# A change to a kernel

A Trainium2 kernel in Tile. Each change is traced through the code before it is run; then its result is given, and at the end why.

## The inputs

From the reference program:

~~~python
D_MODEL = 1024
BATCH = 1
SEQ = 512
DEPTH = 1
HEAD_DIM = 64
BRANCH_W = D_MODEL // 4
N_HEADS_BR = BRANCH_W // HEAD_DIM
N_ATTN_HEADS = 2 * N_HEADS_BR
MOBA_BLOCK = 256
MOBA_TOPK = 3
MOBA_QCHUNK = 128
S5_GROUP = 16
S5_GROUPS = BRANCH_W // S5_GROUP
S5_STATE = 64
HGRN_CHUNK = 64
DIL_PAIRS = ((128, 1), (512, 4), (2048, 16))
DIL_BLOCK = 128
REL_BUCKETS = 32
REL_MAX_DIST = 2048
ALPHA = (2 * DEPTH) ** 0.25
BETA = (8 * DEPTH) ** -0.25
N_IN_SLOTS = 10
IN_COLS = N_IN_SLOTS * BRANCH_W + D_MODEL
LN_EPS = 1e-5
RMS_EPS = 1e-6
NEG = -1e30
kernel_name = 'hymba_moba_s5_hgrn2_dilated_deepnorm'
_first_inputs = setup_inputs
_narrow_inputs = setup_inputs
~~~

The reference program's inputs, by name, type and shape:

~~~text
x: float32 [1, 512, 1024]
w_in: float32 [1, 1024, 3584]
rel_bias: float32 [32, 8]
s5_a_re: float32 [1, 16, 64]
s5_a_im: float32 [1, 16, 64]
s5_log_dt: float32 [1, 16]
s5_b_re: float32 [1, 16, 64, 16]
s5_b_im: float32 [1, 16, 64, 16]
s5_c_re: float32 [1, 16, 16, 64]
s5_c_im: float32 [1, 16, 16, 64]
s5_d: float32 [1, 256]
s5_glu_w: float32 [1, 256, 256]
s5_glu_b: float32 [1, 256]
hgrn_lower: float32 [1, 256]
branch_gain: float32 [1, 1024]
w_out: float32 [1, 1024, 1024]
ln_g: float32 [1, 1024]
ln_b: float32 [1, 1024]
~~~

## The kernel

This version passes the check below. Parts that the changes do not touch are left out, as marked.

~~~python
import math
from contextlib import ExitStack
import numpy as np
import concourse.bass as bass
import concourse.tile as tile
from concourse import mybir
from concourse.masks import make_identity
from concourse._compat import with_exitstack
F32 = mybir.dt.float32
F32R = mybir.dt.float32r
I32 = mybir.dt.int32
AF = mybir.ActivationFunctionType
OP = mybir.AluOpType
PSUM = bass.MemoryType.PSUM
S = 512
D = 1024
NK = 8
W = 256
ALPHA = 2.0 ** 0.25
BIG = 1e30
RMS_EPS = 1e-6
LN_EPS = 1e-5
NBIG = 18
NW = 4
SEQ = "us S qc S S ic H H ka S H H qa S H H kd S H qd S H H va S H vd"
HP = 4000
GROUPS = ["fc", "us", "qc", "ic", "ka", "qa", "kd", "qd", "va", "vd", "g0", "g1", "g2", "g3"]
@with_exitstack
def build(ctx: ExitStack, tc: tile.TileContext, xT, xN, w_in, w_out, ln_g, ln_b,
          relc, consts, s5bc, out):
    nc = tc.nc
    V, A, G, T, Q = nc.vector, nc.scalar, nc.gpsimd, nc.tensor, nc.sync
    cp = ctx.enter_context(tc.tile_pool(name="cp", bufs=1))
    wp = ctx.enter_context(tc.tile_pool(name="wp", bufs=NW))
    xp = ctx.enter_context(tc.tile_pool(name="xp", bufs=8))
    bp = ctx.enter_context(tc.tile_pool(name="bp", bufs=NBIG))
    sp = ctx.enter_context(tc.tile_pool(name="sp", bufs=2))
    ap = ctx.enter_context(tc.tile_pool(name="ap", bufs=3))
    dp = ctx.enter_context(tc.tile_pool(name="dp", bufs=1, space=bass.MemoryType.DRAM))
    pp = ctx.enter_context(tc.tile_pool(name="pp", bufs=2, space=PSUM))
    def big(shape, nm, dt=F32):
        return bp.tile(shape, dt, tag="big", name=nm)
    def ps(nm, tag, shape=(128, 512)):
        return pp.tile(list(shape), F32, tag=tag, name=nm)
# ... lines 45 to 47 left out
    def load_x(k):
        kk, u = k // 2, k % 2
        raw = xraw[kk]
        if u == 0:
            xh.append(xp.tile([128, 2, S], F32R, tag="xs", name=f"xh{kk}"))
            xl.append(xp.tile([128, 2, S], F32R, tag="xs", name=f"xl{kk}"))
        h, l = xh[kk], xl[kk]
        Q.dma_start(raw[:, u], xT[:, k, :])
        A.activation(h[:, u], raw[:, u], AF.Copy)
        V.tensor_tensor(l[:, u], raw[:, u], h[:, u].bitcast(F32), OP.subtract)
    def load_w(g, half):
        with tc.high_priority(offset=HP - 200 if g else 0):
            raw = wp.tile([128, 4, W], F32, tag="raw", name=f"wr{g}_{half}", bufs=3)
            Q.dma_start(raw, w_in[g, half])
            h = wp.tile([128, 4, W], F32R, tag="wh", name=f"wh{g}_{half}")
            l = wp.tile([128, 4, W], F32R, tag="wl", name=f"wl{g}_{half}")
            G.tensor_scalar(h, raw, 1.0, 0.0, OP.mult, OP.add)
            V.tensor_tensor(l, raw, h.bitcast(F32), OP.subtract)
        return h, l
    def xs(lst, k, a=0, b=S):
        return lst[k // 2][:, k % 2, a:b]
    def proj_cm(name, evac, ws=None, k_outer=False):
        g = GROUPS.index(name)
        if ws is None:
            ws = [load_w(g, 0), load_w(g, 1)]
        po = [None, None]
        order = [(k, ct) for k in range(NK) for ct in range(2)] if k_outer else \
                [(k, ct) for ct in range(2) for k in range(NK)]
        for k, ct in order:
            if k == 0:
                po[ct] = ps(f"pj_{name}{ct}", "pj")
            wh, wl = ws[k // 4]
            c = slice(ct * 128, ct * 128 + 128)
            T.matmul(po[ct], wh[:, k % 4, c], xs(xh, k), start=(k == 0), stop=False)
            T.matmul(po[ct], wh[:, k % 4, c], xs(xl, k), start=False, stop=False)
            T.matmul(po[ct], wl[:, k % 4, c], xs(xh, k), start=False, stop=(k == NK - 1))
            if k == NK - 1:
                with tc.high_priority(offset=HP):
                    evac(ct, po[ct])
    def proj_tm(name, evac):
        g = GROUPS.index(name)
        ws = [load_w(g, 0), load_w(g, 1)]
        for tp in range(2):
            po = ps(f"pj_{name}{tp}", "pj", (128, 2, W))
            for t2 in range(2):
                a = (2 * tp + t2) * 128
                for k in range(NK):
                    wh, wl = ws[k // 4]
                    T.matmul(po[:, t2], xs(xh, k, a, a + 128), wh[:, k % 4], start=(k == 0), stop=False)
                    T.matmul(po[:, t2], xs(xh, k, a, a + 128), wl[:, k % 4], start=False, stop=False)
                    T.matmul(po[:, t2], xs(xl, k, a, a + 128), wh[:, k % 4], start=False, stop=(k == NK - 1))
            with tc.high_priority(offset=HP):
                evac(tp, po)
    w0 = [[wp.tile([128, 4, W], dt, tag=tg, name=f"{tg}0_{hf}", bufs=nb) for hf in range(2)]
          for dt, tg, nb in ((F32, "raw", 3), (F32R, "wh", NW), (F32R, "wl", NW))]
    with tc.high_priority(offset=HP):
        for k in range(NK):
            load_x(k)
            raw, h, l = (t[k // 4][:, k % 4] for t in w0)
            Q.dma_start(raw, w_in[0, k // 4, :, k % 4])
            G.tensor_scalar(h, raw, 1.0, 0.0, OP.mult, OP.add)
            V.tensor_tensor(l, raw, h.bitcast(F32), OP.subtract)
    ws_0 = [(w0[1][hf], w0[2][hf]) for hf in range(2)]
    ident = cp.tile([128, 128], F32, name="ident")
    make_identity(nc, ident)
    cst = cp.tile([128, 748], F32, name="cst")
    A.dma_start(cst, consts)
    s5t, d5, glb, low, gn = (cst[:, a:b] for a, b in ((0, 24), (24, 32), (32, 34), (34, 36), (36, 44)))
    glw = cst[:, 44:556].rearrange("p (k c) -> p k c", k=2)
    msk = cst[:, 556:748].bitcast(I32).rearrange("p (l c) -> p l c", l=6)
    relct = big([34, 648], "relct")
    A.dma_start(relct, relc)
    relt = relct[:, 640:648]
    bc = big([128, 4, 8, 32], "bc")
    A.dma_start(bc, s5bc.rearrange("p (a j c) -> p a j c", a=4, j=8))
    lbt = cp.tile([128, 6], F32, name="lbt")
    G.tensor_tensor(lbt[:, 0:2], low, low, OP.subtract)
    A.activation(lbt[:, 2:4], lbt[:, 0:2], AF.Exp)
    rc = cp.tile([128, 2], F32, name="rc")
    V.reciprocal(rc, lbt[:, 2:4])
    G.tensor_tensor(lbt[:, 2:4], lbt[:, 2:4], rc, OP.mult)
    G.tensor_tensor(lbt[:, 4:6], lbt[:, 2:4], lbt[:, 2:4], OP.subtract)
    oml = cp.tile([128, 2], F32, name="oml")
    G.tensor_scalar(oml, lbt[:, 4:6], -1.0, 1.0, OP.mult, OP.add)
    lb = lbt[:, 4:6]
    TB = [big([128, 2, S], f"TB{i}") for i in range(4)]
    NCP = 64
    scr = dp.tile([8, NCP, 640], F32, name="scr")
    def bias_scr():
        bsb = big([8, 640], "bsb")
        for a, n in ((0, 512), (512, 128)):
            pb = ps(f"pb{a}", "sm")
            T.matmul(pb[0:8, 0:n], relt, relct[:, a:a + n], start=True, stop=True)
            V.tensor_copy(bsb[:, a:a + n], pb[0:8, 0:n])
        A.dma_start(scr, bsb.unsqueeze(1).to_broadcast([8, NCP, 640]))
    def load_tb():
        for i in range(4):
            for ph in range(128 // NCP):
                src = bass.AP(scr.tensor, 127 - NCP * ph + 2 * i * NCP * 640, [[639, NCP], [NCP * 640, 2], [1, 512]])
                Q.dma_start(TB[i][NCP * ph:NCP * ph + NCP], src)
    def cmul(eng, o_r, o_i, ar, ai, br, bi, shape, nm):
        t = [sp.tile(list(shape), F32, tag=f"cm{len(shape)}_{i}", name=f"{nm}{i}", bufs=1) for i in range(4)]
        eng.tensor_tensor(t[0], ar, br, OP.mult)
        eng.tensor_tensor(t[1], ai, bi, OP.mult)
        eng.tensor_tensor(t[2], ar, bi, OP.mult)
        eng.tensor_tensor(t[3], ai, br, OP.mult)
        eng.tensor_tensor(o_r, t[0], t[1], OP.subtract)
        eng.tensor_tensor(o_i, t[2], t[3], OP.add)
    MAGIC = 12582912.0
    def exp_small(o, x, kf, r, nm):
        LO = -87.3
# ... lines 159 to 167 left out
        ki = cp.tile([128, 8], I32, name=f"ki{nm}")
# ... lines 169 to 173 left out
    U4 = big([128, 8, 128], "U4")
    def evac_us(ct, po):
        pv = po.rearrange("p (n s) -> p s n", s=4)
        for s in range(4):
            for q in range(4):
                o, i_ = U4[32 * s:32 * s + 32, 4 * ct + q], pv[32 * q:32 * q + 32, s]
                A.activation(o, i_, AF.Copy)
    def s5_gen():
        t = cp.tile([128, 56, 8], F32, name="s5s")
        cnt = [0]
        def sl():
            cnt[0] += 1
            return t[:, cnt[0] - 1]
# ... lines 187 to 198 left out
        c1 = 6.28125
        c2 = 0.0019350051879882812
# ... lines 201 to 205 left out
        sn, hf, cs = sl(), sl(), sl()
        A.activation(sn, r, AF.Sin)
        A.activation(hf, r, AF.Sin, scale=0.5)
# ... lines 209 to 240 left out
        def bcst(v):
            return v.unsqueeze(2).to_broadcast([128, 8, 32])
# ... lines 243 to 248 left out
        nci = sp.tile([128, 8, 32], F32, tag="nci", name="nci", bufs=1)
# ... lines 250 to 252 left out
        for wv, wtt, nm in ((wv_r, wt_r, "r"), (wv_i, wt_i, "i")):
            for hf_ in range(2):
                pt = ps(f"wvt{nm}{hf_}", "sm", (128, 4, 128))
# ... lines 256 to 261 left out
        for hf in range(2):
            for ri, (wv, cc) in enumerate(((wv_r, bc[:, 2]), (wv_i, nci))):
                for jj in range(4):
                    T.matmul(pk[32 * jj:32 * jj + 32, hf], cc[:, 4 * hf + jj],
                             wv[:, 4 * hf + jj].rearrange("p s c -> p (s c)"), start=(ri == 0), stop=(ri == 1),
                             tile_position=(0, 32 * jj))
        kk_ = sp.tile([128, 2, 128], F32, tag="kk", name="kk_", bufs=1)
        A.activation(kk_, pk, AF.Copy)
        pk2 = ps("pk2", "sm", (128, 2, 4, 32))
        for hf in range(2):
            T.transpose(pk2[:, hf].rearrange("p a c -> p (a c)"), kk_[:, hf], ident)
        A.activation(fir[:, :, 3], pk2.rearrange("p h a c -> p (h a) c"), AF.Copy)
        dd = sp.tile([128, 8, 32], F32, tag="dd", name="dd", bufs=1)
        V.tensor_tensor(dd[96:128], ident[96:128, 96:128].unsqueeze(1).to_broadcast([32, 8, 32]),
                        d5[96:128].unsqueeze(2).to_broadcast([32, 8, 32]), OP.mult)
        V.tensor_tensor(fir[96:128, :, 3], fir[96:128, :, 3], dd[96:128], OP.add)
        for t_ in (2, 1, 0):
            for s in range(t_ + 1):
                src = 3 - t_ + s
                A.activation(fir[32 * s:32 * s + 32, :, t_], fir[32 * src:32 * src + 32, :, 3], AF.Copy)
        yield
        tr, ti = big([128, 8, 128], "tr"), big([128, 8, 128], "ti")
# ... lines 284 to 287 left out
        while m < 128:
            br = er.unsqueeze(2).to_broadcast([128, 8, m])
            bi = ei.unsqueeze(2).to_broadcast([128, 8, m])
            tq = big([128, 2, 8, 64], f"tb{m}")
            t4 = [tq[:, i, :, 0:m] for i in range(2)]
            x_r, x_i = tr[:, :, 0:m], ti[:, :, 0:m]
            o_r, o_i = tr[:, :, m:2 * m], ti[:, :, m:2 * m]
# ... lines 295 to 297 left out
            V.tensor_tensor(t4[1], x_i, br, OP.mult)
            V.tensor_tensor(o_r, o_r, t4[0], OP.subtract)
            V.tensor_tensor(o_i, o_i, t4[1], OP.add)
            if 2 * m < 128:
# ... lines 302 to 307 left out
        ta, tb = big([128, 8, 128], "s5ta"), big([128, 8, 128], "s5tb")
        for hf in range(2):
            js = slice(4 * hf, 4 * hf + 4)
            pr, pi = ps(f"vr{hf}", "sm", (128, 4, 128)), ps(f"vi{hf}", "sm", (128, 4, 128))
# ... lines 312 to 331 left out
        for t_ in range(4):
            pr, pi = pw[t_ + 1]
            tt = [sp.tile([128, 8, 32], F32, tag=f"cm3_{i}", name=f"cw{t_}{i}", bufs=1) for i in range(4)]
# ... lines 335 to 342 left out
        for hf in range(2):
            po = ps(f"y4{hf}", "sm", (128, 4, 128))
# ... lines 345 to 356 left out
        for ct in range(2):
            po = ps(f"glu{ct}", "sm", (128, 4, 128))
# ... lines 359 to 363 left out
            pt = ps(f"ybt{tp}", "sm", (128, 2, 2, 128))
# ... lines 365 to 371 left out
    fc = big([128, 2, S], "fc")
    kc = big([128, 2, S], "kc")
    qc = big([128, 2, S], "qc")
    ic = big([128, 4, W], "ic")
    def evac_fc(ct, po):
        A.activation(fc[:, ct], po, AF.Sigmoid)
        V.tensor_scalar(fc[:, ct], fc[:, ct], oml[:, ct:ct + 1], lb[:, ct:ct + 1], OP.mult, OP.add)
        V.tensor_scalar(kc[:, ct], fc[:, ct], -1.0, 1.0, OP.mult, OP.add)
    def evac_qc(ct, po):
        A.activation(qc[:, ct], po, AF.Silu)
    def evac_ic(tp, po):
        A.activation(ic[:, 2 * tp:2 * tp + 2], po, AF.Copy)
    def hgrn_gen():
        st = [big([128, 2, 4, 64], f"st{h}") for h in range(2)]
        def fr(t, m):
            return t.rearrange("p a (n h m) -> p (a n) h m", h=2, m=m)
        def scores(li, m):
            pss = [ps(f"hs{li}_{h}", ("sc", "pt")[h], (128, 2, 4, 64)) for h in range(2)]
            for a in range(2):
                for c2 in range(4):
                    for h, cpar in ((0, 0), (1, 1), (0, 1), (1, 0)):
                        c = 2 * c2 + cpar
                        o = pss[h][64 * cpar:64 * cpar + 64, a, c2]
                        l = kc[64 * h:64 * h + 64, a, 64 * c:64 * c + 64]
                        r = qc[64 * h:64 * h + 64, a, 64 * c:64 * c + 64]
                        if m:
                            o = o.rearrange("p (n h m) -> p h n m", h=2, m=m)[:, 1]
                            r = r.rearrange("p (n h m) -> p h n m", h=2, m=m)[:, 1]
                        T.matmul(o, l, r, start=True, stop=True)
            return pss
        pss = scores(0, 0)
        for h in range(2):
            idb = ident[0:64, 0:64].unsqueeze(1).to_broadcast([64, 8, 64])
            idc = ident[64:128, 64:128].unsqueeze(1).to_broadcast([64, 8, 64])
            for q, im in ((0, idb), (1, idc)):
                sl = slice(64 * q, 64 * q + 64)
                V.tensor_tensor(st[h][sl].rearrange("p a c t -> p (a c) t"),
                                pss[h][sl].rearrange("p a c t -> p (a c) t"), im, OP.mult)
        V.tensor_tensor(qc, qc, fc, OP.mult)
        tot = fc
        yield
        for li, m in enumerate((1, 2, 4, 8, 16, 32)):
            pss = scores(li + 1, m)
            for h in range(2):
                d = "p a c (n h m) -> p (a c) h n m"
                dst = st[h].rearrange(d, h=2, m=m)[:, :, 1]
                src = pss[h].rearrange(d, h=2, m=m)[:, :, 1]
                mm = msk[:, li].rearrange("p (n m) -> p n m", m=m).unsqueeze(1).to_broadcast([128, 8, 32 // m, m])
                V.copy_predicated(dst, mm, src)
            nb = S * 2 // (2 * m)
            tv = tot.rearrange("p a (n h) -> p (a n) h", h=2)
            qv, kv = fr(qc, m), fr(kc, m)
            V.tensor_tensor(qv[:, :, 1], qv[:, :, 1], tv[:, :, 0:1].to_broadcast([128, nb, m]), OP.mult)
            V.tensor_tensor(kv[:, :, 0], kv[:, :, 0], tv[:, :, 1:2].to_broadcast([128, nb, m]), OP.mult)
            nt = sp.tile([128, 2, S // (2 * m)], F32, tag=f"tot{m}", name=f"tot{m}", bufs=1)
            V.tensor_tensor(nt.rearrange("p a n -> p (a n)"), tv[:, :, 0], tv[:, :, 1], OP.mult)
            tot = nt
            yield
        kt = fc.rearrange("p a (c t) -> p a c t", c=4)
        for a in range(2):
            pt = ps(f"kt{a}", "pt", (128, 4, 128))
            for t4 in range(4):
                T.transpose(pt[:, t4], kc[:, a, 128 * t4:128 * t4 + 128], ident)
            A.activation(kt[:, a], pt, AF.Copy)
        yield
        hs = [None] * 8
        hst = [big([128, 4, 2, 128], f"hst{i}") for i in range(2)]
        for c2 in range(4):
            pu = [ps(f"pu{c2}_{q}", ("sc", "pt")[q], (128, 2, 128)) for q in range(2)]
            for a in range(2):
                for q in range(2):
# ... lines 443 to 459 left out
        for t_ in hst:
            G.memset(t_[0:64, :, :, 64:128], 0.0)
            G.memset(t_[64:128, :, :, 0:64], 0.0)
        for tp in range(2):
            po = ps(f"ho{tp}", "sm", (128, 2, W))
            for t2 in range(2):
                c2 = 2 * tp + t2
                for a in range(2):
# ... lines 468 to 474 left out
                    for h in range(2):
                        for q in range(2):
                            c = 2 * c2 + q
                            rq = slice(64 * q, 64 * q + 64)
                            col = slice(128 * a + 64 * h, 128 * a + 64 * h + 64)
                            T.matmul(po[rq, t2, col], st[h][rq, a, c2], ic[rq, c2, col],
                                     start=(c == 0), stop=(c == 0 or h == 1))
            for t2 in range(2):
                A.activation(y[2 * tp + t2][:, 3], po[:, t2], AF.Copy, scale=0.125)
        yield
    qk = {n: bp.tile([128, 2, S], F32, tag="qkt", name=n, bufs=4) for n in ("qa", "ka", "qd", "kd")}
    vt = {n: bp.tile([128, 4, W], F32, tag="vtt", name=n, bufs=2) for n in ("va", "vd")}
    gt = [big([128, 4, W], f"gt{i}") for i in range(4)]
    def evac_q(n, sc):
        def f(ct, po):
            A.activation(qk[n][:, ct], po, AF.Copy, scale=sc)
        return f
    def evac_v(n):
        def f(tp, po):
            A.activation(vt[n][:, 2 * tp:2 * tp + 2], po, AF.Copy)
        return f
    def evac_g(i):
        def f(tp, po):
            A.activation(gt[i][:, 2 * tp:2 * tp + 2], po, AF.Copy)
        return f
    woh, wol = [], []
    def load_wo():
        for k in range(NK):
            raw = wp.tile([128, D], F32, tag="raw", name=f"wor{k}", bufs=3)
            Q.dma_start(raw, w_out[:, k])
            if k < 3:
                h, l = big([128, D], f"woh{k}", F32R), big([128, D], f"wol{k}", F32R)
            elif k < 5:
                h = wp.tile([128, D], F32R, tag="wh", name=f"woh{k}")
                l = wp.tile([128, D], F32R, tag="wl", name=f"wol{k}")
            else:
                h = xp.tile([128, D], F32R, tag="xs", name=f"woh{k}")
                l = xp.tile([128, D], F32R, tag="xs", name=f"wol{k}")
            G.tensor_scalar(h, raw, gn[:, k:k + 1], 0.0, OP.mult, OP.add)
            V.scalar_tensor_tensor(l, raw, gn[:, k:k + 1], h.bitcast(F32), OP.mult, OP.subtract)
            woh.append(h)
            wol.append(l)
    lng = big([128, D], "lng")
    lnb = big([128, D], "lnb")
    mhalf = cp.tile([128, 16], F32, name="mhalf")
    G.memset(mhalf, -0.5)
    def attn_tile(i, y, ssum):
        n = (i + 1) * 128
        for br in range(2):
            q_, k_, v_ = (("qa", "ka", "va"), ("qd", "kd", "vd"))[br]
            oT = [None, None]
            for a in range(2):
                pts = []
                for h in range(2):
                    hd = 4 * br + 2 * a + h
                    rh = slice(64 * h, 64 * h + 64)
                    sc = ps(f"sc{i}_{hd}", "sc")
                    T.matmul(sc[:, 0:n], qk[q_][rh, a, 128 * i:128 * i + 128], qk[k_][rh, a, 0:n],
                             start=True, stop=True)
                    nl = ap.tile([128, S], F32, tag="nl", name=f"nl{i}_{hd}")
                    nm = ap.tile([128, 1], F32, tag="nm", name=f"nm{i}_{hd}")
                    V.tensor_tensor_reduce(nl[:, 0:n], sc[:, 0:n], TB[hd // 2][:, hd % 2, (3 - i) * 128:512], 1.0, 3e38,
                                           OP.add, OP.min, nm)
                    A.activation(nl[:, 0:n], nl[:, 0:n], AF.Exp, bias=nm, scale=-1.0,
                                 accum_out=ssum[:, hd:hd + 1])
                    pt = ps(f"pt{i}_{hd}", "pt", (128, 4, 128))
                    for kt in range(i + 1):
                        T.transpose(pt[:, kt], nl[:, 128 * kt:128 * kt + 128], ident)
                    p_ = ap.tile([128, 4, 128], F32, tag="pT", name=f"pT{i}_{hd}")
                    (V.tensor_copy if hd % 2 else (lambda o, x: A.activation(o, x, AF.Copy)))(
                        p_[:, 0:i + 1], pt[:, 0:i + 1])
                    pts.append(p_)
                po = ps(f"po{i}_{br}{a}", "sm")
                for kt in range(i + 1):
                    for h in range(2):
                        c = 128 * a + 64 * h
                        T.matmul(po[64 * h:64 * h + 64, 0:128], vt[v_][:, kt, c:c + 64], pts[h][:, kt],
                                 start=(kt == 0), stop=(kt == i))
                ot = ap.tile([128, 128], F32, tag="ot", name=f"ot{i}_{br}{a}")
                A.activation(ot, po[:, 0:128], AF.Copy)
                oT[a] = ot
            pt = ps(f"oT{i}_{br}", "sm", (128, 2, 128))
            for a in range(2):
                T.transpose(pt[:, a], oT[a], ident)
            A.activation(y[:, br], pt.rearrange("p a c -> p (a c)"), AF.Copy)
    ms_all = cp.tile([128, 4, 16], F32, name="ms_all")
    rs_all = cp.tile([128, 4, 16], F32, name="rs_all")
    def norm_tile(i, y, ssum):
        yg = y.rearrange("p b (g c) -> p (b g) c", c=64)
        sq = big([128, 16, 64], f"sq{i}")
        A.activation(sq, yg, AF.Square)
        V.tensor_reduce(ms_all[:, i], sq, mybir.AxisListType.X, OP.add)
        s2 = ap.tile([128, 16], F32, tag="s2", name=f"s2{i}")
        V.scalar_tensor_tensor(s2, ssum, RMS_EPS, ssum, OP.mult, OP.mult)
        V.scalar_tensor_tensor(ms_all[:, i], ms_all[:, i], 1.0 / 64, s2, OP.mult, OP.add)
    def rsqrt(o, x, n, nm):
        t = cp.tile([128, n], F32, name=f"rq{nm}")
        oi = o.bitcast(I32)
        V.tensor_scalar(oi, x.bitcast(I32), 1, None, OP.logical_shift_right)
        V.tensor_scalar(oi, oi, -1.0, float(0x5f3759df), OP.mult, OP.add)
        for _ in range(3):
            V.tensor_tensor(t, o, o, OP.mult)
            V.tensor_tensor(t, t, x, OP.mult)
            V.tensor_scalar(t, t, -0.5, 1.5, OP.mult, OP.add)
            V.tensor_tensor(o, o, t, OP.mult)
    def scale_tile(i, y):
        yg = y.rearrange("p b (g c) -> p (b g) c", c=64)
        V.tensor_tensor(yg, yg, rs_all[:, i].unsqueeze(2).to_broadcast([128, 16, 64]), OP.mult)
    def finish_tile(i, y):
        for b in range(4):
            A.activation(gt[b][:, i], gt[b][:, i], AF.Silu)
            V.tensor_tensor(y[:, b], y[:, b], gt[b][:, i], OP.mult)
        yf = y.rearrange("p b c -> p (b c)")
        yh = big([128, NK, 128], f"yh{i}", F32R)
        yl = big([128, NK, 128], f"yl{i}", F32R)
        for b in range(4):
            pt = ps(f"yt{i}_{b}", "pt", (128, 2, 128))
            for k in range(2):
                kk = 2 * b + k
                T.transpose(pt[:, k], yf[:, 128 * kk:128 * kk + 128], ident)
            A.activation(yh[:, 2 * b:2 * b + 2], pt, AF.Copy)
            V.tensor_tensor(yl[:, 2 * b:2 * b + 2], pt, yh[:, 2 * b:2 * b + 2].bitcast(F32), OP.subtract)
        xr = big([128, D], f"xn{i}")
        Q.dma_start(xr, xN[128 * i:128 * i + 128])
        if i == 0:
            Q.dma_start(lng, ln_g.to_broadcast([128, D]))
            Q.dma_start(lnb, ln_b.to_broadcast([128, D]))
        st = ap.tile([128, 2, 6], F32, tag="bst", name=f"bst{i}")
        for hf in range(2):
            cs = slice(512 * hf, 512 * hf + 512)
            po = ps(f"out{i}_{hf}", "pj")
            for k in range(NK):
                T.matmul(po, yh[:, k], woh[k][:, cs], start=(k == 0), stop=False)
                T.matmul(po, yh[:, k], wol[k][:, cs], start=False, stop=False)
                T.matmul(po, yl[:, k], woh[k][:, cs], start=False, stop=(k == NK - 1))
            V.scalar_tensor_tensor(xr[:, cs], xr[:, cs], ALPHA, po, OP.mult, OP.add)
            V.bn_stats(st[:, hf], xr[:, cs])
        mv = ap.tile([128, 2], F32, tag="mv", name=f"mv{i}")
        V.bn_aggr(mv, st)
        rs = ap.tile([128, 2], F32, tag="rs", name=f"rs{i}")
        G.tensor_scalar(rs[:, 0:1], mv[:, 1:2], 1.0, LN_EPS, OP.mult, OP.add)
        G.tensor_tensor(rs[:, 0:1], rs[:, 0:1], mhalf[:, 0:1], OP.pow)
        for hf in range(2):
            cs = slice(512 * hf, 512 * hf + 512)
            V.scalar_tensor_tensor(xr[:, cs], xr[:, cs], mv[:, 0:1], lng[:, cs], OP.subtract, OP.mult)
            V.scalar_tensor_tensor(xr[:, cs], xr[:, cs], rs[:, 0:1], lnb[:, cs], OP.mult, OP.add)
            Q.dma_start(out[128 * i:128 * i + 128, cs], xr[:, cs])
    bias_scr()
    sg_, hg_ = s5_gen(), hgrn_gen()
    projs = {"us": (proj_cm, evac_us), "qc": (proj_cm, evac_qc), "ic": (proj_tm, evac_ic),
             "ka": (proj_cm, evac_q("ka", 1.0)), "qa": (proj_cm, evac_q("qa", -0.125)),
             "kd": (proj_cm, evac_q("kd", 1.0)), "qd": (proj_cm, evac_q("qd", -0.125)),
             "va": (proj_tm, evac_v("va")), "vd": (proj_tm, evac_v("vd"))}
    proj_cm("fc", evac_fc, ws_0, True)
    for tok in SEQ.split():
        if tok == "S":
            next(sg_)
        elif tok == "H":
            next(hg_)
        else:
            f, ev = projs[tok]
            f(tok, ev)
    for g_ in (sg_, hg_):
        assert next(g_, None) is None
    load_tb()
    for i in range(4):
        ssum = ap.tile([128, 16], F32, tag="ss", name=f"ss{i}", bufs=4)
        G.memset(ssum, 1.0)
        attn_tile(i, y[i], ssum)
        norm_tile(i, y[i], ssum)
    proj_tm("g0", evac_g(0))
    rsqrt(rs_all.rearrange("p i g -> p (i g)"), ms_all.rearrange("p i g -> p (i g)"), 64, "a")
    for i in range(4):
        scale_tile(i, y[i])
    for i in range(1, 4):
        proj_tm(f"g{i}", evac_g(i))
    load_wo()
    for i in range(4):
        finish_tile(i, y[i])
def _layouts(x, w_in, rel_bias, s5_a_re, s5_a_im, s5_log_dt, s5_b_re, s5_b_im, s5_c_re, s5_c_im,
             s5_d, s5_glu_w, s5_glu_b, hgrn_lower, branch_gain, w_out, ln_g, ln_b):
    c = np.ascontiguousarray
    x0 = np.asarray(x)[0]
    d = {}
    d["xT"] = c(x0.T.reshape(NK, 128, S).transpose(1, 0, 2))
    d["xN"] = c(x0)
    w = np.asarray(w_in)[0]
    slot = {n: i for i, n in enumerate(["qa", "ka", "va", "us", "qc", "fc", "ic", "qd", "kd", "vd"])}
    order = [0, 3, 1, 2]
    for i, b in enumerate(order):
        slot[f"g{i}"] = 10 + b
    w = w.reshape(2, 4, 128, 14, W)[:, :, :, [slot[g] for g in GROUPS]]
    d["w_in"] = c(w.transpose(3, 0, 2, 1, 4))
    perm = np.concatenate([np.arange(W) + W * b for b in order])
    d["w_out"] = c(np.asarray(w_out)[0][perm].reshape(NK, 128, D).transpose(1, 0, 2))
    gain = np.asarray(branch_gain)[0][perm].reshape(NK, 128).T
    d["ln_g"] = c(np.asarray(ln_g))
    d["ln_b"] = c(np.asarray(ln_b))
    relc = np.zeros((34, 648), np.float32)
    rel = relc[:, 640:]
    rel[:32] = np.asarray(rel_bias)
    rel[32, 0:4] = 1.0
    rel[33, 4:8] = 1.0
    dist = 511 - np.arange(639)
    dpos = np.maximum(dist, 0)
    large = 16 + (np.log(np.maximum(dpos, 1).astype(np.float32) / np.float32(16))
                  / np.float32(math.log(2048 / 16)) * np.float32(16)).astype(np.int32)
    bucket = np.where(dpos < 16, dpos, np.minimum(large, 31))
    relc[bucket, np.arange(639)] = -1.0
    relc[32, :639] = np.where(dist < 0, BIG, 0.0)
    mult = np.zeros(639)
    for win, dil in ((128, 1), (512, 4), (2048, 16)):
        mult += (dist >= 0) & (dist % dil == 0) & (dist <= win)
    relc[33, :639] = np.where(mult > 0, -np.log(np.maximum(mult, 1)), BIG)
    d["relc"] = relc
    def gp(a):
        return np.asarray(a)[0].reshape(8, 2, 64).transpose(1, 2, 0).reshape(128, 8)
    def blk(a):
        o = np.zeros((2, 64, 8, 2, 16), np.float32)
        a = np.asarray(a).reshape(8, 2, 64, 16)
        for g in range(2):
            o[g, :, :, g] = a[:, g].transpose(1, 0, 2)
        return o.reshape(128, 256)
    ld = np.repeat(np.asarray(s5_log_dt)[0].reshape(8, 2).T[:, None], 64, axis=1).reshape(128, 8)
    d["s5bc"] = c(np.concatenate([
        blk(np.asarray(s5_b_re)[0]), blk(np.asarray(s5_b_im)[0]),
        blk(np.asarray(s5_c_re)[0].transpose(0, 2, 1)), blk(np.asarray(s5_c_im)[0].transpose(0, 2, 1))], axis=1))
    mk = np.zeros((128, 6, 32), np.int32)
    s_ = np.arange(128) % 64
    for li in range(6):
        m = 1 << li
        t_ = np.array([t for t in range(64) if (t // m) % 2 == 1])
        mk[:, li] = ((s_[:, None] // (2 * m) == t_[None] // (2 * m)) & ((s_[:, None] // m) % 2 == 0))
    d["consts"] = c(np.concatenate([
        gp(s5_a_re), gp(s5_a_im), ld, np.tile(np.asarray(s5_d)[0].reshape(8, 32).T, (4, 1)),
        np.asarray(s5_glu_b)[0].reshape(2, 128).T, np.asarray(hgrn_lower)[0].reshape(2, 128).T, gain,
        np.asarray(s5_glu_w)[0].reshape(2, 128, W).transpose(1, 0, 2).reshape(128, 2 * W),
        mk.reshape(128, 192).view(np.float32)], axis=1))
    return d
_INS = ["xT", "xN", "w_in", "w_out", "ln_g", "ln_b", "relc", "consts", "s5bc"]
def kernel(**inputs):
    import concourse.bacc as _bacc
    from concourse.bass_utils import run_bass_kernel_spmd as _run
    lay = _layouts(**inputs)
    nc = _bacc.Bacc("TRN2", target_bir_lowering=False, num_devices=1)
    arrays, args = {}, []
    for name in _INS:
        a = lay[name]
        arrays[f"in_{name}_dram"] = a
        args.append(nc.dram_tensor(f"in_{name}_dram", a.shape, mybir.dt.from_np(a.dtype), kind="ExternalInput").ap())
    o = nc.dram_tensor("out_0_dram", (S, D), F32, kind="ExternalOutput").ap()
    with tile.TileContext(nc, schedule_with_timeline_sim=True) as tc:
        build(tc, *args, o)
    r = _run(nc, [arrays], core_ids=[0])
    return np.asarray(r.results[0]["out_0_dram"]).reshape(1, S, D)
~~~

## The check

Each version is built for the chip and then run in the instruction-level simulator with its race detector on. The run must end, and the outputs must be finite and agree with the reference within bounds. A version can fail by a data race, a semaphore race, a deadlock, NaN or inf, wrong values, a read of memory that it has not written, or a refusal by the build. The simulator fills memory that was never written with NaN and refuses most reads of bytes that still belong to an earlier tile. Tile gives a tile its slot at its first write; tiles of one tag take their slots in the order in which the code first writes them, while other ready work may be reordered; a deadlock over slots is found when the kernel is built.

## Change 1, to the kernel above

~~~diff
--- before.py
+++ after.py
@@ -9,6 +9,7 @@
 F32 = mybir.dt.float32
 F32R = mybir.dt.float32r
 I32 = mybir.dt.int32
+BF16 = mybir.dt.bfloat16
 AF = mybir.ActivationFunctionType
 OP = mybir.AluOpType
 PSUM = bass.MemoryType.PSUM
@@ -20,9 +21,12 @@
 BIG = 1e30
 RMS_EPS = 1e-6
 LN_EPS = 1e-5
-NBIG = 18
+NBIG = 14
 NW = 4
-SEQ = "us S qc S S ic H H ka S H H qa S H H kd S H qd S H H va S H vd"
+SEQ = "us B R C S qc S S ic H H ka S H qa S H kd S H qd S H va S H vd"
+WO = [("b", ("big", "big"), None)] + [("b", ("qkt", "qkt"), 4)] * 2 + [("b", ("vtt", "vtt"), 2)] + \
+    [("w", ("wh", "wl"), None)] * 2 + [("x", ("xs", "xs"), None)] * 2
+WARM = 8
 HP = 4000
 GROUPS = ["fc", "us", "qc", "ic", "ka", "qa", "kd", "qd", "va", "vd", "g0", "g1", "g2", "g3"]
 @with_exitstack
@@ -66,7 +70,7 @@
         return h, l
     def xs(lst, k, a=0, b=S):
         return lst[k // 2][:, k % 2, a:b]
-    def proj_cm(name, evac, ws=None, k_outer=False):
+    def proj_cm(name, evac, ws=None, k_outer=False, tag="pj"):
         g = GROUPS.index(name)
         if ws is None:
             ws = [load_w(g, 0), load_w(g, 1)]
@@ -75,7 +79,7 @@
                 [(k, ct) for ct in range(2) for k in range(NK)]
         for k, ct in order:
             if k == 0:
-                po[ct] = ps(f"pj_{name}{ct}", "pj")
+                po[ct] = ps(f"pj_{name}{ct}", tag)
             wh, wl = ws[k // 4]
             c = slice(ct * 128, ct * 128 + 128)
             T.matmul(po[ct], wh[:, k % 4, c], xs(xh, k), start=(k == 0), stop=False)
@@ -98,11 +102,20 @@
                     T.matmul(po[:, t2], xs(xl, k, a, a + 128), wh[:, k % 4], start=False, stop=(k == NK - 1))
             with tc.high_priority(offset=HP):
                 evac(tp, po)
+    with tc.high_priority(offset=HP + 200):
+        wz = big([128, 512], "wz", BF16)
+        V.memset(wz, 0.0)
+        pw_ = ps("warm", "sm")
+        for i in range(WARM):
+            T.matmul(pw_, wz[:, 0:128], wz, start=(i == 0), stop=(i == WARM - 1))
     w0 = [[wp.tile([128, 4, W], dt, tag=tg, name=f"{tg}0_{hf}", bufs=nb) for hf in range(2)]
           for dt, tg, nb in ((F32, "raw", 3), (F32R, "wh", NW), (F32R, "wl", NW))]
     with tc.high_priority(offset=HP):
+        cst = cp.tile([128, 44], F32, name="cst")
         for k in range(NK):
             load_x(k)
+            if k == 1:
+                Q.dma_start(cst, consts[:, 0:44])
             raw, h, l = (t[k // 4][:, k % 4] for t in w0)
             Q.dma_start(raw, w_in[0, k // 4, :, k % 4])
             G.tensor_scalar(h, raw, 1.0, 0.0, OP.mult, OP.add)
@@ -110,16 +123,16 @@
     ws_0 = [(w0[1][hf], w0[2][hf]) for hf in range(2)]
     ident = cp.tile([128, 128], F32, name="ident")
     make_identity(nc, ident)
-    cst = cp.tile([128, 748], F32, name="cst")
-    A.dma_start(cst, consts)
+    relct = bp.tile([34, 648], F32, tag="qkt", name="relct", bufs=4)
+    relt = relct[:, 640:648]
     s5t, d5, glb, low, gn = (cst[:, a:b] for a, b in ((0, 24), (24, 32), (32, 34), (34, 36), (36, 44)))
-    glw = cst[:, 44:556].rearrange("p (k c) -> p k c", k=2)
-    msk = cst[:, 556:748].bitcast(I32).rearrange("p (l c) -> p l c", l=6)
-    relct = big([34, 648], "relct")
-    A.dma_start(relct, relc)
-    relt = relct[:, 640:648]
-    bc = big([128, 4, 8, 32], "bc")
-    A.dma_start(bc, s5bc.rearrange("p (a j c) -> p a j c", a=4, j=8))
+    cst2 = cp.tile([128, 800], F32, name="cst2")
+    glw = cst2[:, 0:512].rearrange("p (k c) -> p k c", k=2)
+    msk = cst2[:, 512:800].bitcast(I32).rearrange("p (l c) -> p l c", l=3)
+    bc = bp.tile([128, 4, 8, 32], F32, tag="vtt", name="bc", bufs=2)
+    loads = {"B": lambda: Q.dma_start(bc, s5bc.rearrange("p (a j c) -> p a j c", a=4, j=8)),
+             "R": lambda: (Q.dma_start(relct, relc), bias_scr()),
+             "C": lambda: Q.dma_start(cst2, consts[:, 44:844])}
     lbt = cp.tile([128, 6], F32, name="lbt")
     G.tensor_tensor(lbt[:, 0:2], low, low, OP.subtract)
     A.activation(lbt[:, 2:4], lbt[:, 0:2], AF.Exp)
@@ -134,7 +147,7 @@
     NCP = 64
     scr = dp.tile([8, NCP, 640], F32, name="scr")
     def bias_scr():
-        bsb = big([8, 640], "bsb")
+        bsb = bp.tile([8, 640], F32, tag="qkt", name="bsb", bufs=4)
         for a, n in ((0, 512), (512, 128)):
             pb = ps(f"pb{a}", "sm")
             T.matmul(pb[0:8, 0:n], relt, relct[:, a:a + n], start=True, stop=True)
@@ -271,7 +284,7 @@
         for hf in range(2):
             T.transpose(pk2[:, hf].rearrange("p a c -> p (a c)"), kk_[:, hf], ident)
         A.activation(fir[:, :, 3], pk2.rearrange("p h a c -> p (h a) c"), AF.Copy)
-        dd = sp.tile([128, 8, 32], F32, tag="dd", name="dd", bufs=1)
+        dd = sp.tile([128, 8, 32], F32, tag="kk", name="dd", bufs=1)
         V.tensor_tensor(dd[96:128], ident[96:128, 96:128].unsqueeze(1).to_broadcast([32, 8, 32]),
                         d5[96:128].unsqueeze(2).to_broadcast([32, 8, 32]), OP.mult)
         V.tensor_tensor(fir[96:128, :, 3], fir[96:128, :, 3], dd[96:128], OP.add)
@@ -288,7 +301,7 @@
         while m < 128:
             br = er.unsqueeze(2).to_broadcast([128, 8, m])
             bi = ei.unsqueeze(2).to_broadcast([128, 8, m])
-            tq = big([128, 2, 8, 64], f"tb{m}")
+            tq = bp.tile([128, 2, 8, 64], F32, tag="tbt", name=f"tb{m}", bufs=1)
             t4 = [tq[:, i, :, 0:m] for i in range(2)]
             x_r, x_i = tr[:, :, 0:m], ti[:, :, 0:m]
             o_r, o_i = tr[:, :, m:2 * m], ti[:, :, m:2 * m]
@@ -383,50 +396,83 @@
         A.activation(ic[:, 2 * tp:2 * tp + 2], po, AF.Copy)
     def hgrn_gen():
         st = [big([128, 2, 4, 64], f"st{h}") for h in range(2)]
-        def fr(t, m):
-            return t.rearrange("p a (n h m) -> p (a n) h m", h=2, m=m)
-        def scores(li, m):
-            pss = [ps(f"hs{li}_{h}", ("sc", "pt")[h], (128, 2, 4, 64)) for h in range(2)]
+        qbt = bp.tile([128, 2, 1792], F32, tag="gtt", name="qbt", bufs=1)
+        def scores(nm, shape, col):
+            pss = {}
+            for a in range(2):
+                for h in range(2):
+                    pss[h, a] = ps(f"hs{nm}_{h}{a}", ("sc", "pt")[h], (128, 4, shape))
             for a in range(2):
                 for c2 in range(4):
                     for h, cpar in ((0, 0), (1, 1), (0, 1), (1, 0)):
                         c = 2 * c2 + cpar
-                        o = pss[h][64 * cpar:64 * cpar + 64, a, c2]
-                        l = kc[64 * h:64 * h + 64, a, 64 * c:64 * c + 64]
-                        r = qc[64 * h:64 * h + 64, a, 64 * c:64 * c + 64]
-                        if m:
-                            o = o.rearrange("p (n h m) -> p h n m", h=2, m=m)[:, 1]
-                            r = r.rearrange("p (n h m) -> p h n m", h=2, m=m)[:, 1]
-                        T.matmul(o, l, r, start=True, stop=True)
+                        rh = slice(64 * h, 64 * h + 64)
+                        o, r = col(pss[h, a][64 * cpar:64 * cpar + 64, c2], rh, a, c)
+                        T.matmul(o, kc[rh, a, 64 * c:64 * c + 64], r, start=True, stop=True)
             return pss
-        pss = scores(0, 0)
+        pss = scores("d", 64, lambda o, rh, a, c: (o, qc[rh, a, 64 * c:64 * c + 64]))
         for h in range(2):
-            idb = ident[0:64, 0:64].unsqueeze(1).to_broadcast([64, 8, 64])
-            idc = ident[64:128, 64:128].unsqueeze(1).to_broadcast([64, 8, 64])
-            for q, im in ((0, idb), (1, idc)):
-                sl = slice(64 * q, 64 * q + 64)
-                V.tensor_tensor(st[h][sl].rearrange("p a c t -> p (a c) t"),
-                                pss[h][sl].rearrange("p a c t -> p (a c) t"), im, OP.mult)
-        V.tensor_tensor(qc, qc, fc, OP.mult)
-        tot = fc
-        yield
-        for li, m in enumerate((1, 2, 4, 8, 16, 32)):
-            pss = scores(li + 1, m)
+            for a in range(2):
+                for q in range(2):
+                    sl = slice(64 * q, 64 * q + 64)
+                    V.tensor_tensor(st[h][sl, a], pss[h, a][sl],
+                                    ident[sl, sl].unsqueeze(1).to_broadcast([64, 4, 64]), OP.mult)
+        yield
+        qb = [qbt[:, i] for i in range(2)]
+        def view(i, m):
+            return qb[i].rearrange("p (x s m) -> p x s m", s=7, m=m)
+        q4 = qc.rearrange("p a (x j) -> p (a x) j", j=4)
+        f4 = fc.rearrange("p a (x j) -> p (a x) j", j=4)
+        v = view(0, 1)[:, :, :, 0]
+        V.tensor_tensor(v[:, :, 0:2], q4[:, :, 0:2], f4[:, :, 0:2], OP.mult)
+        V.tensor_tensor(v[:, :, 4:7:2], q4[:, :, 2:4], f4[:, :, 2:4], OP.mult)
+        tot = fc.rearrange("p a t -> p (a t)")
+        for li, m in enumerate((1, 4, 16)):
+            X = 256 // m
+            v = view(li % 2, m)
+            tv = tot.rearrange("p (x j) -> p x j", j=4)
+            bq = [128, X, m]
+            V.tensor_tensor(v[:, :, 5], v[:, :, 6], tv[:, :, 2:3].to_broadcast(bq), OP.mult)
+            V.tensor_tensor(v[:, :, 2:4].rearrange("p x s m -> p x (s m)"), v[:, :, 4:6].rearrange("p x s m -> p x (s m)"),
+                            tv[:, :, 1:2].to_broadcast([128, X, 2 * m]), OP.mult)
+            nn = 16 // m
+            def col(o, rh, a, c):
+                x0 = (a * 8 + c) * nn
+                return (o.rearrange("p (n s) -> p n s", n=nn),
+                        v[rh, x0:x0 + nn, 1:7].rearrange("p n s m -> p n (s m)"))
+            pss = scores(str(li), 96, col)
+            sf = sp.tile([128, X, 2], F32, tag=f"sf{m}", name=f"sf{m}", bufs=1)
+            nt = sp.tile([128, X], F32, tag=f"tot{m}", name=f"tot{m}", bufs=1)
+            V.tensor_tensor(sf[:, :, 1], tv[:, :, 2], tv[:, :, 3], OP.mult)
+            V.tensor_tensor(sf[:, :, 0], tv[:, :, 1], sf[:, :, 1], OP.mult)
+            V.tensor_tensor(nt, tv[:, :, 0], sf[:, :, 0], OP.mult)
+            if li < 2:
+                w = view(1 - li % 2, 4 * m)
+                src = v.rearrange("p (x j) s m -> p x j s m", j=4)
+                t0 = tv.rearrange("p (x i) j -> p x i j", i=4)
+                for jj, sl in ((0, slice(0, 2)), (2, slice(4, 7, 2))):
+                    A.activation(w[:, :, sl, 0:m], src[:, :, jj:jj + 2, 0], AF.Copy)
+                    V.tensor_tensor(w[:, :, sl, m:4 * m], src[:, :, jj:jj + 2, 1:4].rearrange("p x j s m -> p x j (s m)"),
+                                    t0[:, :, jj:jj + 2, 0:1].to_broadcast([128, X // 4, 2, 3 * m]), OP.mult)
+            else:
+                w = qc.rearrange("p a (c t) -> p (a c) t", t=64)
+                A.activation(w[:, :, 0:m], v[:, :, 0], AF.Copy)
+                V.tensor_tensor(w[:, :, m:], v[:, :, 1:4].rearrange("p x s m -> p x (s m)"),
+                                tv[:, :, 0:1].to_broadcast([128, X, 3 * m]), OP.mult)
+            kv = kc.rearrange("p a (x j m) -> p (a x) j m", j=4, m=m)
+            V.tensor_tensor(kv[:, :, 0:2], kv[:, :, 0:2], sf.unsqueeze(3).to_broadcast([128, X, 2, m]), OP.mult)
+            V.tensor_tensor(kv[:, :, 2], kv[:, :, 2], tv[:, :, 3:4].to_broadcast(bq), OP.mult)
             for h in range(2):
-                d = "p a c (n h m) -> p (a c) h n m"
-                dst = st[h].rearrange(d, h=2, m=m)[:, :, 1]
-                src = pss[h].rearrange(d, h=2, m=m)[:, :, 1]
-                mm = msk[:, li].rearrange("p (n m) -> p n m", m=m).unsqueeze(1).to_broadcast([128, 8, 32 // m, m])
-                V.copy_predicated(dst, mm, src)
-            nb = S * 2 // (2 * m)
-            tv = tot.rearrange("p a (n h) -> p (a n) h", h=2)
-            qv, kv = fr(qc, m), fr(kc, m)
-            V.tensor_tensor(qv[:, :, 1], qv[:, :, 1], tv[:, :, 0:1].to_broadcast([128, nb, m]), OP.mult)
-            V.tensor_tensor(kv[:, :, 0], kv[:, :, 0], tv[:, :, 1:2].to_broadcast([128, nb, m]), OP.mult)
-            nt = sp.tile([128, 2, S // (2 * m)], F32, tag=f"tot{m}", name=f"tot{m}", bufs=1)
-            V.tensor_tensor(nt.rearrange("p a n -> p (a n)"), tv[:, :, 0], tv[:, :, 1], OP.mult)
+                for a in range(2):
+                    dst = st[h][:, a].rearrange("p c (n s) -> p c n s", n=nn)
+                    src = pss[h, a].rearrange("p c (n s) -> p c n s", n=nn)
+                    for d0, s0, n_, o_ in ((m, 0, 3, 0), (2 * m, 3 * m, 2, 48), (3 * m, 5 * m, 1, 80)):
+                        mm = msk[:, li, o_:o_ + 16 * n_].rearrange("p (n s) -> p n s", n=nn)
+                        V.copy_predicated(dst[:, :, :, d0:4 * m], mm.unsqueeze(1).to_broadcast([128, 4, nn, n_ * m]),
+                                          src[:, :, :, s0:s0 + n_ * m])
             tot = nt
             yield
+        tot = tot.rearrange("p (a c) -> p a c", a=2)
         kt = fc.rearrange("p a (c t) -> p a c t", c=4)
         for a in range(2):
             pt = ps(f"kt{a}", "pt", (128, 4, 128))
@@ -484,7 +530,8 @@
         yield
     qk = {n: bp.tile([128, 2, S], F32, tag="qkt", name=n, bufs=4) for n in ("qa", "ka", "qd", "kd")}
     vt = {n: bp.tile([128, 4, W], F32, tag="vtt", name=n, bufs=2) for n in ("va", "vd")}
-    gt = [big([128, 4, W], f"gt{i}") for i in range(4)]
+    gta = bp.tile([128, 4, 4, W], F32, tag="gtt", name="gta", bufs=1)
+    gt = [gta[:, i] for i in range(4)]
     def evac_q(n, sc):
         def f(ct, po):
             A.activation(qk[n][:, ct], po, AF.Copy, scale=sc)
@@ -502,14 +549,9 @@
         for k in range(NK):
             raw = wp.tile([128, D], F32, tag="raw", name=f"wor{k}", bufs=3)
             Q.dma_start(raw, w_out[:, k])
-            if k < 3:
-                h, l = big([128, D], f"woh{k}", F32R), big([128, D], f"wol{k}", F32R)
-            elif k < 5:
-                h = wp.tile([128, D], F32R, tag="wh", name=f"woh{k}")
-                l = wp.tile([128, D], F32R, tag="wl", name=f"wol{k}")
-            else:
-                h = xp.tile([128, D], F32R, tag="xs", name=f"woh{k}")
-                l = xp.tile([128, D], F32R, tag="xs", name=f"wol{k}")
+            pool, tags, nb = WO[k]
+            h, l = ({"b": bp, "w": wp, "x": xp}[pool].tile([128, D], F32R, tag=t_, name=f"{n_}{k}", bufs=nb)
+                    for t_, n_ in zip(tags, ("woh", "wol")))
             G.tensor_scalar(h, raw, gn[:, k:k + 1], 0.0, OP.mult, OP.add)
             V.scalar_tensor_tensor(l, raw, gn[:, k:k + 1], h.bitcast(F32), OP.mult, OP.subtract)
             woh.append(h)
@@ -580,57 +622,64 @@
     def scale_tile(i, y):
         yg = y.rearrange("p b (g c) -> p (b g) c", c=64)
         V.tensor_tensor(yg, yg, rs_all[:, i].unsqueeze(2).to_broadcast([128, 16, 64]), OP.mult)
-    def finish_tile(i, y):
+    yhs, yls, xrs = {}, {}, {}
+    def prep_tile(i, y):
+        xr = xrs[i] = big([128, D], f"xn{i}")
+        Q.dma_start(xr, xN[128 * i:128 * i + 128])
+        if i == 0:
+            Q.dma_start(lng, ln_g.to_broadcast([128, D]))
+            Q.dma_start(lnb, ln_b.to_broadcast([128, D]))
         for b in range(4):
             A.activation(gt[b][:, i], gt[b][:, i], AF.Silu)
             V.tensor_tensor(y[:, b], y[:, b], gt[b][:, i], OP.mult)
         yf = y.rearrange("p b c -> p (b c)")
-        yh = big([128, NK, 128], f"yh{i}", F32R)
-        yl = big([128, NK, 128], f"yl{i}", F32R)
+        yh, yl = (big([128, NK, 128], f"{n_}{i}", F32R) for n_ in ("yh", "yl"))
+        yhs[i], yls[i] = yh, yl
         for b in range(4):
-            pt = ps(f"yt{i}_{b}", "pt", (128, 2, 128))
+            pt = ps(f"yt{i}_{b}", ("pt", "sm")[b % 2], (128, 2, 128))
             for k in range(2):
                 kk = 2 * b + k
                 T.transpose(pt[:, k], yf[:, 128 * kk:128 * kk + 128], ident)
             A.activation(yh[:, 2 * b:2 * b + 2], pt, AF.Copy)
             V.tensor_tensor(yl[:, 2 * b:2 * b + 2], pt, yh[:, 2 * b:2 * b + 2].bitcast(F32), OP.subtract)
-        xr = big([128, D], f"xn{i}")
-        Q.dma_start(xr, xN[128 * i:128 * i + 128])
-        if i == 0:
-            Q.dma_start(lng, ln_g.to_broadcast([128, D]))
-            Q.dma_start(lnb, ln_b.to_broadcast([128, D]))
-        st = ap.tile([128, 2, 6], F32, tag="bst", name=f"bst{i}")
-        for hf in range(2):
-            cs = slice(512 * hf, 512 * hf + 512)
-            po = ps(f"out{i}_{hf}", "pj")
+    def out_tile(i):
+        yh, yl = yhs[i], yls[i]
+        xr = xrs[i]
+        cols = ((0, 512), (512, 512)) if i < 3 else ((0, 512), (512, 256), (768, 256))
+        st = ap.tile([128, 3, 6], F32, tag="bst", name=f"bst{i}")
+        for n_, (c0, w_) in enumerate(cols):
+            cs = slice(c0, c0 + w_)
+            po = ps(f"out{i}_{n_}", ("pj", "sc")[(i + n_) % 2] if n_ < 2 else "sm")[:, 0:w_]
             for k in range(NK):
                 T.matmul(po, yh[:, k], woh[k][:, cs], start=(k == 0), stop=False)
                 T.matmul(po, yh[:, k], wol[k][:, cs], start=False, stop=False)
                 T.matmul(po, yl[:, k], woh[k][:, cs], start=False, stop=(k == NK - 1))
             V.scalar_tensor_tensor(xr[:, cs], xr[:, cs], ALPHA, po, OP.mult, OP.add)
-            V.bn_stats(st[:, hf], xr[:, cs])
+            V.bn_stats(st[:, n_], xr[:, cs])
         mv = ap.tile([128, 2], F32, tag="mv", name=f"mv{i}")
-        V.bn_aggr(mv, st)
+        V.bn_aggr(mv, st[:, 0:len(cols)])
         rs = ap.tile([128, 2], F32, tag="rs", name=f"rs{i}")
         G.tensor_scalar(rs[:, 0:1], mv[:, 1:2], 1.0, LN_EPS, OP.mult, OP.add)
         G.tensor_tensor(rs[:, 0:1], rs[:, 0:1], mhalf[:, 0:1], OP.pow)
-        for hf in range(2):
-            cs = slice(512 * hf, 512 * hf + 512)
-            V.scalar_tensor_tensor(xr[:, cs], xr[:, cs], mv[:, 0:1], lng[:, cs], OP.subtract, OP.mult)
-            V.scalar_tensor_tensor(xr[:, cs], xr[:, cs], rs[:, 0:1], lnb[:, cs], OP.mult, OP.add)
-            Q.dma_start(out[128 * i:128 * i + 128, cs], xr[:, cs])
-    bias_scr()
+        last = ((0, 384, V), (384, 704, V), (704, 1024, G)) if i == 3 else ((0, 512, V), (512, 1024, V))
+        for c0, c1, e in last:
+            cs = slice(c0, c1)
+            e.scalar_tensor_tensor(xr[:, cs], xr[:, cs], mv[:, 0:1], lng[:, cs], OP.subtract, OP.mult)
+            e.scalar_tensor_tensor(xr[:, cs], xr[:, cs], rs[:, 0:1], lnb[:, cs], OP.mult, OP.add)
+            (A if e is G else Q).dma_start(out[128 * i:128 * i + 128, cs], xr[:, cs])
     sg_, hg_ = s5_gen(), hgrn_gen()
     projs = {"us": (proj_cm, evac_us), "qc": (proj_cm, evac_qc), "ic": (proj_tm, evac_ic),
              "ka": (proj_cm, evac_q("ka", 1.0)), "qa": (proj_cm, evac_q("qa", -0.125)),
              "kd": (proj_cm, evac_q("kd", 1.0)), "qd": (proj_cm, evac_q("qd", -0.125)),
              "va": (proj_tm, evac_v("va")), "vd": (proj_tm, evac_v("vd"))}
-    proj_cm("fc", evac_fc, ws_0, True)
+    proj_cm("fc", evac_fc, ws_0, True, "sc")
     for tok in SEQ.split():
         if tok == "S":
             next(sg_)
         elif tok == "H":
             next(hg_)
+        elif tok in loads:
+            loads[tok]()
         else:
             f, ev = projs[tok]
             f(tok, ev)
@@ -642,15 +691,17 @@
         G.memset(ssum, 1.0)
         attn_tile(i, y[i], ssum)
         norm_tile(i, y[i], ssum)
+        rsqrt(rs_all[:, i], ms_all[:, i], 16, f"a{i}")
+        scale_tile(i, y[i])
     proj_tm("g0", evac_g(0))
-    rsqrt(rs_all.rearrange("p i g -> p (i g)"), ms_all.rearrange("p i g -> p (i g)"), 64, "a")
-    for i in range(4):
-        scale_tile(i, y[i])
     for i in range(1, 4):
         proj_tm(f"g{i}", evac_g(i))
     load_wo()
+    prep_tile(0, y[0])
     for i in range(4):
-        finish_tile(i, y[i])
+        if i < 3:
+            prep_tile(i + 1, y[i + 1])
+        out_tile(i)
 def _layouts(x, w_in, rel_bias, s5_a_re, s5_a_im, s5_log_dt, s5_b_re, s5_b_im, s5_c_re, s5_c_im,
              s5_d, s5_glu_w, s5_glu_b, hgrn_lower, branch_gain, w_out, ln_g, ln_b):
     c = np.ascontiguousarray
@@ -699,17 +750,20 @@
     d["s5bc"] = c(np.concatenate([
         blk(np.asarray(s5_b_re)[0]), blk(np.asarray(s5_b_im)[0]),
         blk(np.asarray(s5_c_re)[0].transpose(0, 2, 1)), blk(np.asarray(s5_c_im)[0].transpose(0, 2, 1))], axis=1))
-    mk = np.zeros((128, 6, 32), np.int32)
+    mk = np.zeros((128, 3, 96), np.int32)
     s_ = np.arange(128) % 64
-    for li in range(6):
-        m = 1 << li
-        t_ = np.array([t for t in range(64) if (t // m) % 2 == 1])
-        mk[:, li] = ((s_[:, None] // (2 * m) == t_[None] // (2 * m)) & ((s_[:, None] // m) % 2 == 0))
+    for li in range(3):
+        m = 4 ** li
+        o_ = 0
+        for jk in range(3):
+            t_ = np.array([t for t in range(64) if (t // m) % 4 > jk])
+            mk[:, li, o_:o_ + len(t_)] = (s_[:, None] // (4 * m) == t_[None] // (4 * m)) & ((s_[:, None] // m) % 4 == jk)
+            o_ += len(t_)
     d["consts"] = c(np.concatenate([
         gp(s5_a_re), gp(s5_a_im), ld, np.tile(np.asarray(s5_d)[0].reshape(8, 32).T, (4, 1)),
         np.asarray(s5_glu_b)[0].reshape(2, 128).T, np.asarray(hgrn_lower)[0].reshape(2, 128).T, gain,
         np.asarray(s5_glu_w)[0].reshape(2, 128, W).transpose(1, 0, 2).reshape(128, 2 * W),
-        mk.reshape(128, 192).view(np.float32)], axis=1))
+        mk.reshape(128, 288).view(np.float32)], axis=1))
     return d
 _INS = ["xT", "xN", "w_in", "w_out", "ln_g", "ln_b", "relc", "consts", "s5bc"]
 def kernel(**inputs):
~~~

### Trace

1. Hunks in order.
 - Constants: `NBIG` 18→14, new `SEQ`, `WO`, `WARM`.
 - `proj_cm` gains `tag`; `fc` now uses PSUM tag `sc`.
 - Warm-up: `wz` (bf16, tag `big`), `pw_` (`sm`).
 - `cst` cut to 44 columns and loaded on Q; `cst2` of 800 columns.
 - `relct`, `bsb` go to `qkt`, `bc` to `vtt`; `loads` lambdas.
 - `dd` shares `kk`; `tq` moves to `tbt`, one slot.
 - `hgrn_gen` goes from six radix-2 levels to three radix-4 ones, with `qbt` in `gtt`.
 - `gta` shares `gtt`; `load_wo` follows `WO`.
 - `finish_tile` splits into `prep_tile`/`out_tile`; the last tile has three column blocks and one GpSimd part.
 - `rsqrt`/`scale_tile` run per tile.
 - Host masks become 3×96.

2. Do the tokens still exhaust the generators? S: old 8, new 1+2+1+1+1+1+1 = 8. H: old 2+2+2+1+2+1 = 10, new 2+1+1+1+1+1 = 7. Old printed yields are 1+6+1+1 = 9, so one lies in the omitted lines. New: 1+3+1+1+1 = 7. The assert on `next(g_, None)` is met.

3. Warm-up: is `wz` written before it is read? `V.memset(wz, 0.0)` covers all 512 columns, and the eight matmuls write one 2 KiB bank with start on the first only. `pw_` is never read. bf16 inputs into fp32 PSUM are legal.

4. Constants: `consts` is 24+8+2+2+8 = 44, then 512, then 288, total 844. `consts[:, 44:844]` fills `cst2` exactly; `msk` is 512:800 = 3·96. `lbt` reads `low` from `cst`, loaded at k == 1 earlier in the code. `glw` and `msk` are read only in stages traced after token C. `bias_scr` is named inside a lambda called after its definition. Each reader has a writer.

5. Shared tags. `qkt`, 4 slots: relct, bsb, ka, qa, kd, qd, then woh1, wol1, woh2, wol2. kd needs relct released, whose last reads are the `pb` matmuls; qd needs bsb released by the `scr` DMA; both are traced earlier. `vtt`: bc, va, vd, woh3, wol3; vd takes bc's slot after all eight S calls. `gtt`: qbt, then gta, first written by g0's evacuation after HGRN. `dd` comes after the transposes of `kk_`. One `tq` per m is reused serially along the chain through `tr`/`ti`. The order holds wherever the printed lines show it; bc's omitted readers are not visible.

6. Could `big` at 14 deadlock in the tail? Suppose the four `y` also sit there (their allocation is left out). Then y 4, woh0, wol0, xn0, lng, lnb, yh0, yl0 make 11; y0 goes, 10; prep 1 gives 13, y1 goes, 12. prep 2 adds xn2 and yh2 for 14, and yl2 needs a slot from out_tile(0), traced earlier and needing no new `big` tile. The same holds for prep 3 after out_tile(1). During S5 the count depends partly on omitted tiles; bc, bsb, relct and the tq's have left the tag. No cycle appears.

7. Space in bytes: `big` −16384, `gtt` +16384, `tbt` +4096, constants about +400, `dd` −1024, and `bst` under +150. The tot tags were 2048+1024+512+256+128+64 = 4032; new tot 1344 plus sf 2688 = 4032. Growth is near 3.6 KB. The full total cannot be formed, since some allocations are omitted.

8. HGRN views: 7·m·(256/m) = 1792 for each m. At m=1, slots 0, 1, 4, 6 take q0, q1, q2, q3 times own f. Slot 5 = slot 6·f2 = q3f2; slots 2, 3 = slots 4, 5·f1 = q2f1, q3f2f1. All seven are written before `v[rh, x0:x0+nn, 1:7]` is read. Key block 0 needs slots 1–3, block 1 slots 4–5, block 2 slot 6: column starts 0, 3m, 5m, just as the copy loop has them.

9. Masks: jk=0 has 48 columns, jk=1 has 32 at 48, jk=2 has 16 at 80. At m=4, nn=4: 48 → 4×12, destination 4:16 is 12; 32 → 4×8, destination 8:16; 16 → 4×4, destination 12:16. At m=16, nn=1: 48, 32, 16. At m=1, nn=16: 3, 2, 1. Shapes agree, and ascending t matches group order. Unmasked columns keep the zeros left by the identity product.

10. Next level: `w[..., 0:m]` takes slot 0, `w[..., m:4m]` slots 1–3 times f0, giving q1f0, q2f1f0, q3f2f1f0: the right prefixes. `jj` 0 writes slots 0, 1; `jj` 2 writes slots 4, 6. Buffers alternate 0→1→0, and li=2 reads view(0,16). `kc` is multiplied by f1f2f3, f2f3, f3 after the scores read it in trace order, so Tile carries the WAR. `tot` goes 1024→256→64→16, and 16 reshapes to [2,8]. The final `qc` write covers 0:16 and 16:64. Recurrence correct.

11. Does a PSUM bank receive two row tiles? The Trainium skill warns that different row tiles writing one bank collide. Each `pss[h, a]` takes only rows 64h, with two column tiles, which may share a bank. 4·96·4 = 1536 bytes fits. Four tiles use two `sc` and two `pt` slots, first written in creation order. Each start matmul stands alone, so clearing bits costs nothing.

12. Per-tile `rsqrt` reads `ms_all[:, i]`, just written by `norm_tile`; `scale_tile` reads `rs_all[:, i]`. Branches 2 and 3 of `y` were traced in the generators before, branches 0 and 1 in `attn_tile` just before `norm_tile`.

13. Output: for i=3, 512+256+256 columns, statistics in 3 rows, `st[:, 0:3]`; for others rows 0:2, so row 2 is never read. Do unequal blocks spoil the variance? The six-value statistics would have to carry counts; the Trainium skill does not say. No printed line shows equal weighting. Final slices 0:384, 384:704, 704:1024 cover the row. The GpSimd part has only SBUF operands, so the skill's ban on PSUM for GpSimd is not touched; its DMA is issued from A after it by dependency.

14. Weights: woh6–7 wait for `xs` released by g3; woh4–5 use `wh`/`wl`. Each `WO` entry gives two tiles of 4096 bytes, eight entries for NK.

15. Weighing: no certain fault was found. The riskiest new access is the radix-4 read of `qbt` slots 1:7, closed by the writes to slots 5 and 2:4 just before `scores`. What remains is `big` at 14 during S5, the unequal `bn_stats` blocks, and space. The forecast is that the version passes.

Verdict before the run: it passes the check (chance of passing: 77 in 100).

### Result

The version was refused by the build.

~~~text
ValueError: I-3426: Engine Pool is invalid for TensorScalarPtr instruction. Must be DVE. A scalar_tensor_tensor runs only on the Vector engine (DVE), and the compiler refuses the program. Use nc.vector.scalar_tensor_tensor
  line 781, in kernel: build(tc, *args, o)
  line 704, in build: out_tile(i)
  line 667, in out_tile: e.scalar_tensor_tensor(xr[:, cs], xr[:, cs], mv[:, 0:1], lng[:, cs], OP.subtract, OP.mult)
~~~

## Trying a fix

The build refuses a scalar_tensor_tensor on Pool, which belongs to the Vector engine alone. The tuple `last` gives columns 704 to 1024 of tile i == 3 to `G`, and the loop calls `e.scalar_tensor_tensor` on whichever engine the tuple names. The first such call, with `mv[:, 0:1]` and `lng`, is the one reported at line 667; the next call, with `rs[:, 0:1]` and `lnb`, is the same slip. Before the change both ran on `V`. No other printed GpSimd line uses this form. The repair must compute the same normalisation from forms that Pool takes. `G.tensor_scalar` with a per-partition operand and `G.tensor_tensor` already stand in the kernel. Moving the block to `V` would also build, but would give up the split over two engines.

~~~diff
--- before.py
+++ after.py
@@ -665,6 +665,11 @@
         for c0, c1, e in last:
             cs = slice(c0, c1)
-            e.scalar_tensor_tensor(xr[:, cs], xr[:, cs], mv[:, 0:1], lng[:, cs], OP.subtract, OP.mult)
-            e.scalar_tensor_tensor(xr[:, cs], xr[:, cs], rs[:, 0:1], lnb[:, cs], OP.mult, OP.add)
+            if e is G:
+                G.tensor_scalar(xr[:, cs], xr[:, cs], mv[:, 0:1], rs[:, 0:1], OP.subtract, OP.mult)
+                G.tensor_tensor(xr[:, cs], xr[:, cs], lng[:, cs], OP.mult)
+                G.tensor_tensor(xr[:, cs], xr[:, cs], lnb[:, cs], OP.add)
+            else:
+                V.scalar_tensor_tensor(xr[:, cs], xr[:, cs], mv[:, 0:1], lng[:, cs], OP.subtract, OP.mult)
+                V.scalar_tensor_tensor(xr[:, cs], xr[:, cs], rs[:, 0:1], lnb[:, cs], OP.mult, OP.add)
             (A if e is G else Q).dma_start(out[128 * i:128 * i + 128, cs], xr[:, cs])
     sg_, hg_ = s5_gen(), hgrn_gen()
~~~

The Pool block becomes (x - mean) * rs * lng + lnb, the same value up to rounding, with every operand in SBUF and no new tile. A small risk is the Pool `tensor_scalar` with two per-partition operands, a form used in print only on `V`. The larger risk is what the refusal hid: scheduling with `big` at 14 slots, the SBUF total, and the left-out lines around the radix-4 state. These keep the chance well below certainty. Chance of passing: 74 in 100.

The patched version passed the check.

The run confirms that the build takes the three GpSimd instructions, the `tensor_scalar` with two per-partition operands among them, and that the outputs stay within bounds; the patched version was not run on a chip. The patch cures the fault. It adds no ordering beyond the data's own and keeps the two-engine split. It gives up only the two-instruction form for that block, and multiplies by `rs` before `lng`. No other printed line needs mending.

## Why change 1 failed

The rule that decides the case comes from the build's message: a `scalar_tensor_tensor` runs on the Vector engine alone, wherever its operands lie. The operands here, `xr`, `mv`, `rs`, `lng` and `lnb`, are all SBUF tiles, so the opcode's engine is the objection and memory access is not. Before the change, fixed `V.` calls kept these lines legal; for `i` of 0, 1 and 2 the tuple still names `V`.

On a chip. The build refuses this version, so no program exists and nothing reaches a chip.

The trace in hindsight. Step 13 went wrong. It reached the line and closed it with "The GpSimd part has only SBUF operands, so the skill's ban on PSUM for GpSimd is not touched". That tests memory legality only and assumes that Pool accepts the instruction. The printed code gave a sign: every other `scalar_tensor_tensor` shown is on `V`, while `G` gets `tensor_scalar`, `tensor_tensor` and `memset`. This does not prove the rule, but it marks the call as the first of its kind on that engine, and step 15 should have ranked it above the `qbt` read. Step 15's remaining doubts, `big` at 14, the unequal `bn_stats` blocks and space, did not stop the patched version, which keeps all three. Step 9 is also too narrow where it says "Unmasked columns keep the zeros left by the identity product": an entry that the mask does not select keeps whatever `st` held, which can be a diagonal product or an earlier level's score as well as a zero. The refusal does not turn on this.

To carry over. When a change moves an instruction to another engine, check that the engine accepts that opcode as well as its operands' memory; `scalar_tensor_tensor` runs only on the Vector engine here, and an engine passed as a variable in a tuple hides the move.
